# A change to a kernel

A Trainium2 kernel in raw Bass. Each change is traced through the code before it is run; then its result is given, and at the end why.

## The inputs

From the reference program:

~~~python
D_MODEL = 1024
BATCH = 1
SEQ = 128
DEPTH = 2
DEC_BATCH = 1
DEC_SEQ = 256
PAST_LEN = 128
GRID_W = 64
N_EVEN = (DEPTH + 1) // 2
N_ODD = DEPTH // 2
ROPE_THETA = 10000.0
Q_BLOCK = 128
EPS = 1e-6
DN_ALPHA = (2 * DEPTH) ** 0.25
DN_BETA = (8 * DEPTH) ** -0.25
H_A = 4
D_A = 64
H_B = 8
B_NOPE = 64
B_ROPE = 32
B_V = 64
B_QRANK = 256
B_KVRANK = 128
H_C = 8
G_C = 2
D_C = 64
H_D = 8
D_D = 64
NA_ROWS = 8
NA_COLS = 16
PEER_HEADS = 8
PEER_KEYS = 128
PEER_EXPERTS = PEER_KEYS * PEER_KEYS
PEER_DKEY = 256
PEER_TOPK = 16
PEER_CHUNK = 128
EVEN_SIZES = (H_A * 2 * D_A, H_A * 2 * D_A, H_A * 2 * D_A, B_QRANK, B_KVRANK, B_ROPE)
ODD_SIZES = (H_C * D_C, G_C * D_C, G_C * D_C, H_D * D_D, H_D * D_D, H_D * D_D)
EVEN_IN = 3 * H_A * 2 * D_A + B_QRANK + B_KVRANK + B_ROPE
ODD_IN = H_C * D_C + 2 * G_C * D_C + 3 * H_D * D_D
EVEN_MIX = H_A * 2 * D_A + H_B * B_V
ODD_MIX = H_C * D_C + H_D * D_D
kernel_name = 'hybrid_diffusion_prefix_step'
~~~

The reference program's inputs, by name, type and shape:

~~~text
x_prompt: float32 [1, 128, 1024]
x_sample: float32 [1, 256, 1024]
cache_a_k: float32 [1, 1, 128, 4, 2, 64]
cache_a_v: float32 [1, 1, 128, 4, 128]
cache_b_ckv: float32 [1, 1, 128, 128]
cache_b_kr: float32 [1, 1, 128, 32]
cache_c_k: float32 [1, 1, 128, 2, 64]
cache_c_v: float32 [1, 1, 128, 2, 64]
cache_d_k: float32 [1, 1, 128, 8, 64]
cache_d_v: float32 [1, 1, 128, 8, 64]
c: float32 [1, 1024]
c_ctx: float32 [1024]
w_mod: float32 [2, 1024, 6144]
b_mod: float32 [2, 6144]
ln1_g: float32 [2, 1024]
ln1_b: float32 [2, 1024]
ln2_g: float32 [2, 1024]
ln2_b: float32 [2, 1024]
ev_w_in: float32 [1, 1024, 1952]
ev_lam_q1: float32 [1, 64]
ev_lam_k1: float32 [1, 64]
ev_lam_q2: float32 [1, 64]
ev_lam_k2: float32 [1, 64]
ev_g_sub: float32 [1, 128]
ev_g_cq: float32 [1, 256]
ev_w_uq: float32 [1, 256, 768]
ev_g_ckv: float32 [1, 128]
ev_w_ukv: float32 [1, 128, 1024]
ev_w_out: float32 [1, 1024, 1024]
od_w_in: float32 [1, 1024, 2304]
od_g_qn: float32 [1, 64]
od_g_kn: float32 [1, 64]
od_rpb: float32 [1, 8, 15, 31]
od_w_out: float32 [1, 1024, 1024]
pk_w_q: float32 [2, 1024, 2048]
pk_k1: float32 [2, 128, 128]
pk_k2: float32 [2, 128, 128]
pk_u: float32 [2, 16384, 1024]
pk_v: float32 [2, 16384, 1024]
~~~

## The kernel

This version passes the check below. Parts that the changes do not touch are left out, as marked.

~~~python
from contextlib import ExitStack
import concourse.bass as bass
from concourse import mybir
F32 = mybir.dt.float32
U32 = mybir.dt.uint32
F32R = mybir.dt.float32r
F16 = mybir.dt.float16
ALU = mybir.AluOpType
ACT = mybir.ActivationFunctionType
AX = mybir.AxisListType
P = 128
D = 1024
KC = D // P
NT = 3
TOK = NT * P
# ... lines 16 to 20 left out
RING = 4
HEADS = 8
TOPK = 16
KEYS = 128
# ... lines 25 to 35 stand in the diff
IN_W = (1952, 2304)
MODS = LAYERS * 6 * KC
MOD_N = MODS * P
MOD_FIRST = 4
MOD_STAGES = {"mod_b": (4, 8), "mod_c": (12, 6), "mod_d": (18, 6)}
MOD_BATCHES = ((0, 16), (16, 56), (72, 24))
C_ID, C_IOTA, C_ONES, C_N = 0, 128, 256, 384
# ... lines 43 to 49 left out
A_VR = A_KR + 4 * 768
A_CA = A_VR + 4 * 512
A_CB = A_CA + 2 * 512
A_QT = A_CB + 256
A_KT = A_QT + 8 * TOK
A_P = A_KT + 8 * 512
A_PT = A_P + 2 * TOK
A_TMP = A_PT + 2 * TOK
A_TAB = A_TMP + 2048
A_MROW = A_TAB + T_N
# ... lines 60 to 66 stand in the diff
Q_TV = Q_IF + NT * 16 * 16
Q_TP = Q_TV + NT * 128
Q_AB = Q_TP + NT * 128
Q_ABF = Q_AB + 2 * NT * 128
Q_EQ = Q_ABF + 2 * NT * 128
Q_ID = Q_EQ + 2048
# ... lines 73 to 96 stand in the diff
    **dict.fromkeys(("gt_ps", "gt_evicted"), [4, 4, 4, 4]),
    **dict.fromkeys(("h_act", "xhi_act", "xlo_dve", "xlo_pool"), [3, 3, 3, 3]),
    **dict.fromkeys(("var", "std", "factors", "centred", "scaled"), [3, 3, 3, 3]),
    **dict.fromkeys(("qk_ps",), [16, 16, 10, 16]),
# ... lines 101 to 110 stand in the diff
    **dict.fromkeys(("s_ready",), [12, 12]),
    **dict.fromkeys(("pr_evicted",), [12, 15]),
    **dict.fromkeys(("o_turned", "oT_hi", "oT_ready"), [6, 6]),
    **dict.fromkeys(("it_ready", "pick_ps"), [3, 3]),
# ... lines 115 to 117 left out
def since(name, n):
    return sum(SIGNALS[name][:n])
def build(nc, a):
    ctx = ExitStack()
    with ctx:
        sems = {}
        def sem(name):
            if name not in sems:
                sems[name] = ctx.enter_context(nc.semaphore(name))
            return sems[name]
# ... lines 128 to 139 stand in the diff
        mod = sb("mod", MODS * 2)
        bmod = sb("bmod", MODS)
        cT = sb("cT", 16)
        cs = sb("cs", 16)
# ... lines 144 to 152 left out
        ss = sb("ss", 32)
        ss2 = sb("ss2", 32)
        ps = ctx.enter_context(nc.psum_tensor("ps", [P, 8, 512], F32))
        def ar(off, n):
            return arena[:, off:off + n]
        uq_w, ukv_w, ckvT = ar(A_KT, 1536), ar(A_KT + 1536, 1024), ar(A_KT + 2560, 512)
        cqT = ar(A_P, 2 * TOK)
        ident = const[:, C_ID:C_ID + 128]
# ... lines 161 to 167 stand in the diff
        def gate_room(n):
            return ar(Q_GT if n % 2 else A_GT, 2 * D).rearrange("p (c d) -> p c d", c=2)
        def norm_room(n):
            return ar(Q_LN if n % 2 else A_LN, 2 * D)
# ... lines 172 to 175 left out
        def f32(x):
            return x.bitcast(F32)
        slot = [ring[:, n * 1024:(n + 1) * 1024] for n in range(RING)]
        slot_hi = [ring_hi[:, n * 1024:(n + 1) * 1024] for n in range(RING)]
        slot_lo = [ring_lo[:, n * 1024:(n + 1) * 1024] for n in range(RING)]
        GL = ar(Q_GL, GLS * STOK).rearrange("p (s t) -> p s t", s=GLS)
        SW = ar(Q_SW, STOK)
        HP = ar(Q_HP, D)
        HSEL, GATEP, WSEL = (ar(Q_SEL + P * i, P) for i in range(3))
# ... lines 185 to 192 stand in the diff
        VR = ar(A_VR, 4 * 512).rearrange("p (b n) -> p b n", b=4)
        CA = ar(A_CA, 1024).rearrange("p (j n) -> p j n", j=2)
        CB = ar(A_CB, 256)
        QT = ar(A_QT, 8 * TOK).rearrange("p (j t) -> p j t", j=8)
# ... lines 197 to 202 left out
                return PR[:, t, c:c + n]
            return QR[:, t, c - 512:c - 512 + n] if l == 0 else PR[:, t, c + 256:c + 256 + n]
# ... lines 205 to 212 stand in the diff
        start, size, total = {}, {}, 0
        for l in range(LAYERS):
# ... lines 215 to 219 left out
        def turn_of(c):
            return c // RING + 1
# ... lines 222 to 228 stand in the diff
            split_turns.append(counts[c % RING])
        def split_turn(c):
            return split_turns[c]
        def u_chunk(l, b):
            c0 = start["uv", l]
# ... lines 234 to 240 stand in the diff
            return sem(f"slot_loaded{pos}")
        def wait_loaded(engine, c):
            engine.wait_ge(loaded(c % RING), 16 * (turn_of(c) + MOD_FIRST))
# ... lines 244 to 248 left out
        def mod_used(pos):
            return sem(f"mod_used{pos}")
        def hi_done(pos):
            return sem(f"slot_hi{pos}")
        def lo_done(pos):
            return sem(f"slot_lo{pos}")
        def used(pos):
            return sem(f"slot_used{pos}")
# ... lines 257 to 301 left out
        def _(sp):
            def load(c, src):
                pos = c % RING
                if c - RING in raw:
                    sp.wait_ge(used(pos), turn_of(c - RING))
                else:
                    sp.wait_ge(lo_done(pos), split_turn(c - RING))
                sp.dma_start(slot[pos], src).then_inc(loaded(pos), 16)
            def stream(stage, src, first=0, last=None):
                for c in range(first, src.shape[0] if last is None else last):
                    g = start[stage] + c
                    if g < RING:
                        sp.wait_ge(mod_used(g), MOD_FIRST)
                        sp.dma_start(slot[g], src[c]).then_inc(loaded(g), 16)
                    else:
                        load(g, src[c])
            def position_bias(n):
                r, h = n // HEADS, n % HEADS
                if n == 0:
                    sp.wait_ge(sem("skew"), 16)
# ... lines 322 to 324 left out
                sp.dma_start(dst, src).then_inc(sem("bias_in"), 16)
            for g in range(MOD_FIRST):
                for s in range(RING):
                    if g:
                        sp.wait_ge(mod_used(s), g)
                    sp.dma_start(slot[s], a["w_mod"][g * RING + s]).then_inc(loaded(s), 16)
            for l in range(LAYERS):
                stream(("in", l), a[f"w_in{l}"])
                for stage in (("mod_b", "mod_c"), ("mod_d",))[l]:
                    first, groups = MOD_STAGES[stage]
# ... lines 335 to 342 left out
                u, v = a["u"][l], a["v"][l]
                def store(b):
# ... lines 345 to 371 stand in the diff
        def _(pool):
            pool.dma_start(cT[:, :], a["cT"]).then_inc(sem("cT_in"), 16)
# ... lines 374 to 381 left out
            def store(dst, src, name):
                pool.dma_start(dst, src).then_inc(sem(name), 16)
            def low(c):
                pos = c % RING
                pool.wait_ge(hi_done(pos), split_turn(c))
                pool.tensor_tensor(slot_lo[pos], slot[pos], f32(slot_hi[pos]), ALU.subtract
                                   ).then_inc(lo_done(pos), 1)
            def split(first, last):
                for c in range(first, min(last, total)):
                    if c not in raw:
                        low(c)
            def ahead(stage, first=0, last=None):
                split(start[stage] + first + RING, start[stage] + (size[stage] if last is None else last) + RING)
            def features(n):
# ... lines 396 to 402 stand in the diff
                               ).then_inc(sem("ln_in"), 16)
            def norm_bias(n, t):
                pool.wait_ge(sem("scaled"), since("scaled", n) + t + 1)
                pool.tensor_tensor(Xv[:, t, :], Xv[:, t, :], norm_room(n)[:, D:2 * D], ALU.add
                                   ).then_inc(sem(f"x_ready{n + 1}"), 1)
            def gather(l, r):
                if r >= ROWS:
                    pool.wait_ge(sem("row_used"), since("row_used", l) + r - ROWS + 1)
                where, table = (ROWU, a["u_rows"]) if r < P else (ROWV, a["v_rows"])
                k = r % P
                pool.indirect_dma_start(row[r % ROWS], None, table, bass.IndirectOffsetOnAxis(where[:, k:k + 1], axis=0)
                                        ).then_inc(sem(f"row_in{r % ROWS}"), 16)
# ... lines 415 to 436 stand in the diff
            split(0, RING)
            for l in range(LAYERS):
# ... lines 439 to 465 left out
                if l == 0:
                    pool.dma_start(skew,
                                   a["rpb"].unsqueeze(1).to_broadcast([120, 64, 127])).then_inc(sem("skew"), 16)
# ... lines 469 to 476 left out
                first = start["q", l]
# ... lines 478 to 493 left out
        def _(pe):
            mm = pe.matmul
# ... lines 496 to 539 left out
            def gate(n, c, q, bank):
                pe.wait_ge(sem("diag"), since("diag", n) + c + 1)
                mm(ps[:, bank, :], ones, diag_room(n, c)[:, 512 * q:512 * q + 512], start=True, stop=True
                   ).then_inc(sem("gt_ps"), 1)
            def project(stage, width, columns, between=None):
                groups = (width + 511) // 512
                def share(g, q, t):
                    n = min(512, width - 512 * g)
                    pos = (start[stage] + 4 * g + q) % RING
# ... lines 549 to 583 left out
                pe.wait_ge(sem("xlo_dve"), since("xlo_dve", n) + t + 1)
                pe.wait_ge(sem("xlo_pool"), since("xlo_pool", n) + t + 1)
            def columns_of(c, out, first=0):
                pos = c % RING
                pe.wait_ge(lo_done(pos), split_turn(c))
                for k in range(KC):
                    r = slice(P * k, P * k + P)
                    ins = parts(out, (slot_hi[pos][:, r], slot_lo[pos][:, r]), (xh[:, k, first:], xl[:, k, first:]),
                                k == 0, k == KC - 1)
                ins.then_inc(used(pos), 1)
            def attention(l, g, mods=None):
                d, nk, kmap, _ = group(l, g)
# ... lines 596 to 612 left out
                for i in range(N + 3):
                    if i < N:
                        j, t = JOBS[i]
                        k0, kn = (0, P) if t == 0 else (P, TOK)
# ... lines 617 to 642 left out
            def latent():
# ... lines 644 to 667 left out
                for b in range(4):
                    for q in range(2):
                        pe.wait_ge(sem("up_ready"), n - 3)
                        mm(ps[:, 4 + n % 4, :], ckvT[:, P * b:P * b + P], ukv_w[:, 512 * q:512 * q + 512],
                           start=True, stop=True).then_inc(sem("up_ps"), 1)
                        n += 1
# ... lines 674 to 680 stand in the diff
                for c in range(17):
                    if c < 16:
# ... lines 683 to 697 left out
            def picks(l):
                pe.wait_ge(sem("s_ready"), since("s_ready", l) + 12)
# ... lines 700 to 775 stand in the diff
                n = 2 * l
# ... lines 777 to 807 left out
                project(("out", l), D, lambda t: pe.wait_ge(sem("oT_ready"), since("oT_ready", l) + 2 * t + 2),
# ... lines 809 to 815 left out
        def _(act):
            fn = act.activation
# ... lines 818 to 837 left out
            fn(lam[:, 2:4], lam[:, 0:2], ACT.Exp).then_inc(sem("lam_exp"), 1)
            def high(c):
                pos = c % RING
                wait_loaded(act, c)
                fn(slot_hi[pos], slot[pos], ACT.Copy).then_inc(hi_done(pos), 1)
            def done(c):
                act.wait_ge(used(c % RING), turn_of(c))
# ... lines 845 to 852 left out
            def features(n):
# ... lines 854 to 857 left out
                for t in range(NT):
# ... lines 859 to 870 stand in the diff
                   ).then_inc(sem("gt_evicted"), 1)
            def attention(l, g, mods=None):
                d, nk, kmap, scale = group(l, g)
                for n in range(1, 8 + nk, 2):
                    act.wait_ge(sem("qk_ps"), since("qk_ps", 2 * l + g) + n + 1)
                    if n < 8:
                        fn(QT[0:d, n, :], ps[0:d, 6 + n % 2, 0:TOK], ACT.Copy).then_inc(sem("qkT_act"), 1)
                        if (l, g) == (1, 0):
                            done(start["in", l] + size["in", l] - 4 + n // 2)
                    else:
                        fn(KT[0:d, n - 8, :], ps[0:d, 6 + n % 2, :], ACT.Copy).then_inc(sem("qkT_act"), 1)
                N = len(JOBS)
                biased = l == 1 and g == 1
                for i in range(N + 2):
                    if i < N:
                        j, t = JOBS[i]
                        kn = P if t == 0 else TOK
# ... lines 888 to 894 left out
                    if i >= 2:
                        m = i - 2
                        j, t = JOBS[m]
                        kn = P if t == 0 else TOK
# ... lines 899 to 901 left out
                        fn(PT[:, m % 2, 0:kn], ps[:, 2 + m % 2, 0:kn], ACT.Copy).then_inc(sem("pT_ready"), 1)
# ... lines 903 to 906 left out
            def root(dst, src, scale, wait, done, pieces=1):
                act.wait_ge(sem(wait), pieces)
                fn(dst, src, ACT.Sqrt, scale=scale, bias=epsc).then_inc(sem(done), 1)
            def queries(l):
                for q in range(2):
                    act.wait_ge(sem("hp_ps"), since("hp_ps", l) + q + 1)
                    fn(HP[:, 512 * q:512 * q + 512], ps[:, 4 + q, :], ACT.Copy).then_inc(sem("hp_ready"), 1)
                for c in range(17):
                    if c < 16:
                        g = start["q", l] + c
                        act.wait_ge(used(g % RING), turn_of(g))
                        if c >= 2:
                            act.wait_ge(sem("s_ps"), since("s_ps", l) + c - 1)
                        fn(ar(Q_QS, 2 * TOK)[:, TOK * (c % 2):TOK * (c % 2) + TOK], ps[:, 6 + c % 2, 0:TOK],
                           ACT.Copy).then_inc(sem("qs_ready"), 1)
                        done(g)
                    if c >= 1 and c % 4 == 0:
                        cg = c // 4 - 1
                        act.wait_ge(sem("s_ps"), since("s_ps", l) + 4 * cg + 4)
                        for t in range(NT):
                            o = Q_S + t * 2048 + 512 * cg
# ... lines 928 to 961 stand in the diff
                        exponents(1, P, STOK)
# ... lines 963 to 995 stand in the diff
            def deviation(n, t):
                act.wait_ge(sem("var"), since("var", n) + t + 1)
                fn(rstd[:, t:t + 1], mv[:, 2 * t + 1:2 * t + 2], ACT.Sqrt, bias=epsc).then_inc(sem("std"), 1)
# ... lines 999 to 1003 left out
            for l in range(LAYERS):
                n = 2 * l
                features(n)
                for g in range((IN_W[l] + 511) // 512):
# ... lines 1008 to 1012 left out
                    for t in range(NT):
                        if last and t < NT - 1:
                            act.wait_ge(sem("rows_ps"), since("rows_ps", n) + t + 1)
                        elif last:
                            c = start["in", l] + 4 * g + 3
                            act.wait_ge(used(c % RING), turn_of(c))
# ... lines 1019 to 1079 left out
        def _(dve):
            linked = [0]
            def link(ins):
                linked[0] += 1
                ins.then_inc(sem("dve_link"), 1)
                dve.wait_ge(sem("dve_link"), linked[0])
            tt, ts, stt = dve.tensor_tensor, dve.tensor_scalar, dve.scalar_tensor_tensor
# ... lines 1087 to 1119 left out
            def features(n):
                l, w = n // 2, n % 2
                if n:
                    dve.wait_ge(sem(f"state{(n - 1) // 2}"), 64)
                for t in range(NT):
# ... lines 1125 to 1136 stand in the diff
                    tt(diag_room(n, c).rearrange("p (k n) -> p k n", k=KC),
                       ident.unsqueeze(1).to_broadcast([P, KC, P]),
                       modv[:, l, 3 * w + 2, :, c:c + 1].to_broadcast([P, KC, P]), ALU.mult
                       ).then_inc(sem("diag"), 1)
            def out_columns(l):
                for b in range(6):
# ... lines 1143 to 1145 left out
                    tt(xl[:, 4 * q:4 * q + 4, r], ps[:, b, :].rearrange("p (k n) -> p k n", k=4),
                       f32(xh[:, 4 * q:4 * q + 4, r]), ALU.subtract).then_inc(sem("oT_ready"), 1)
            def norm(n):
# ... lines 1149 to 1153 left out
                def residual(t):
                    sampled = n % 2 == 0 or t > 0
                    if n % 2:
                        if t:
                            c = v_chunk(n // 2, KEYS - 1)
                            dve.wait_ge(used(c % RING), turn_of(c))
                    else:
                        c = start["out", n // 2]
                        if t == 0:
                            dve.wait_ge(used((c + 3) % RING), turn_of(c + 3))
                        if t < NT - 1:
                            dve.wait_ge(sem("rows_ps"), since("rows_ps", n + 1) + t + 1)
                        else:
                            dve.wait_ge(used((c + 7) % RING), turn_of(c + 7))
# ... lines 1168 to 1197 left out
            def rope(x, heads, half, cosv, sinv, done=None):
                tmp = TMP[:, 0:heads * 2 * half].rearrange("p (h n) -> p h n", h=heads)
                def over(v):
                    return v.unsqueeze(1).to_broadcast([P, heads, v.shape[-1]])
# ... lines 1202 to 1280 left out
            def attention(l, g):
                d, nk, kmap, scale = group(l, g)
# ... lines 1283 to 1297 left out
                for i in range(N + 3):
                    m = i - 3
                    if i < N:
                        j, t = JOBS[i]
                        kn = P if t == 0 else TOK
# ... lines 1303 to 1319 left out
                    if m >= 0:
                        j, t = JOBS[m]
                        c0, dv = out_cols(l, g, j)
# ... lines 1323 to 1339 left out
            def retrieve(l):
# ... lines 1341 to 1385 left out
                def pairs(first, last):
                    r, n = P * first, P * (last - first)
                    pos = ar(Q_TP + r, n).bitcast(U32)
# ... lines 1389 to 1412 left out
                first, second = ar(Q_ID, P), ar(Q_ID + NT * P, P)
# ... lines 1414 to 1417 left out
                dve.tensor_copy(ss[:, 24:25], ss[:, 0:1]).then_inc(sem("p_rows"), 1)
                winners(1, NT)
                gates(0, 0, 1, GATEP)
# ... lines 1421 to 1462 stand in the diff
                    row_in(k)
                    dve.tensor_tensor_reduce(row[k % ROWS], row[k % ROWS], HP, 1.0, 0.0, ALU.mult, ALU.add,
                                             HSEL[:, k:k + 1]).then_inc(sem("row_used"), 1)
# ... lines 1466 to 1468 left out
                def accumulate(k):
                    row_in(P + k)
                    x = row[(P + k) % ROWS]
                    if k:
                        dve.wait_ge(sem("row_used"), at["row_used"] + P + k)
# ... lines 1474 to 1518 stand in the diff
            for l in range(LAYERS):
                n = 2 * l
# ... lines 1521 to 1532 left out
def kernel(**inputs):
# ... lines 1534 to 1563 left out
    c0 = np.clip(qc - 8, 0, 48)
# ... lines 1565 to 1613 left out
~~~

## The check

Each version is built for the chip and then run in the instruction-level simulator with its race detector on. The run must end, and the outputs must be finite and agree with the reference within bounds. A version can fail by a data race, a semaphore race, a deadlock, NaN or inf, wrong values, a read of memory that it has not written, or a refusal by the build. The simulator fills memory that was never written with NaN and refuses most reads of bytes that still belong to an earlier tile. The race detector takes semaphore waits and drains, with what follows from them, as order. Queue order serves between TensorE's matmuls and transposes, except in the row-tile case below; on another engine it does not order a compute instruction's write after an earlier compute instruction's read, whatever the distance. It also counts as data races, when nothing orders them, two engines on one PSUM bank and 32-partition quadrant, reads included; two matmuls from different row tiles of one tiling mode into one bank and quadrant; and two Pool instructions in which different Q7 cores both read or both write the same 16 partitions, the cores being counted from each operand's start partition. A wait on an engine's compute instruction covers its earlier compute instructions. Most reads of SBUF or PSUM bytes last written under another tensor's name are refused, padding included.

## Change 1, to the kernel above

~~~diff
--- before.py
+++ after.py
@@ -25,11 +25,10 @@
 STOK = TOK - P
 QUARTER = 32
 PIECE = 8
-PAIRS = STOK // PIECE
-G_N = QUARTER * STOK
+PIECES = STOK // PIECE
 SPILL = 64
 PLAIN = 36
-HF_ROW = 3
+BUILT = 62
 ROWS = 6
 GLS = 4
 G_SCALE = 16384.0
@@ -60,7 +59,10 @@
 A_MCOL = A_MROW + 512
 A_N = A_MCOL + 512
 A_BIAS, A_SC = A_QR, A_QR + 4096
-Q_S = 0
+SLAB = 44096
+Q_G = SLAB - KEYS * STOK
+S_HI = 29760
+Q_S = Q_G
 Q_V = Q_S + NT * 16 * 128
 Q_I = Q_V + NT * 16 * 16
 Q_IF = Q_I + NT * 16 * 16
@@ -73,24 +75,25 @@
 Q_QS = Q_ID + 3 * NT * 128
 Q_W32 = Q_QS
 Q_KEYS = Q_QS + 2 * TOK
-assert A_CA <= Q_KEYS and Q_KEYS + 2 * KEYS <= A_QT
-Q_OA = 2 * G_N
+assert Q_KEYS + 2 * KEYS <= A_TAB and A_N <= S_HI
 OA_N = KEYS * PIECE // 2
-OB_N = QUARTER * PIECE
+Q_HFS = 0
+Q_HP = Q_HFS + KC * STOK
+Q_GL = Q_HP + D
+Q_SEL = Q_GL + GLS * STOK
+Q_ROWS = Q_SEL + 5 * P
+Q_HFP = Q_ROWS
+Q_OA = Q_ROWS
 Q_OB = Q_OA + 2 * OA_N
-Q_E2 = Q_OB + 2 * OB_N * 2
-Q_IOT = Q_E2 + OB_N
-Q_IT = Q_IOT + OA_N
-Q_SW = Q_IT + 2 * STOK
-Q_GL = Q_SW + STOK
-Q_HP = Q_GL + GLS * STOK
-Q_SEL = Q_HP + D
-Q_IOE = Q_SEL + 5 * P
-Q_ROWS = Q_IOE + KEYS // 2
-assert Q_KEYS + 2 * KEYS <= Q_OA
-ARENA = max(A_N, Q_ROWS + ROWS * D)
+Q_E2 = Q_OB + 4 * OA_N
+Q_IOT = Q_E2 + 2 * OA_N
+Q_IOE = Q_IOT + OA_N
+Q_IT = Q_IOE + KEYS // 2
+Q_LO = Q_IT + 3 * STOK // 2
+Q_SW = Q_LO + STOK
+assert Q_SW + STOK <= Q_G and Q_ROWS + ROWS * D <= Q_G
 A_GT, A_LN, A_DIAG, A_WORK = A_QT, A_KT, A_P, A_QT + 2 * D
-Q_GT, Q_LN, Q_DIAG, Q_WORK = 3 * D, 5 * D, 7 * D, Q_OA
+Q_GT, Q_LN, Q_DIAG, Q_WORK = Q_G, Q_G + 2 * D, Q_G + 4 * D, Q_G + 5 * D
 SIGNALS = {
     **dict.fromkeys(("h_turned",), [6, 6, 6, 6]),
     **dict.fromkeys(("diag",), [2, 2, 2, 2]),
@@ -101,10 +104,9 @@
     **dict.fromkeys(("qkT_dve", "qkT_act"), [8, 8, 5, 8]),
     **dict.fromkeys(("sc_ps", "p_ready", "pT_ready", "pT_ps", "o_ps", "o_ready", "mx"), [24, 24, 24, 24]),
     **dict.fromkeys(("rows_ps",), [2, 2, 2, 2]),
-    **dict.fromkeys(("g_ps", "g_ready", "oh_ready", "e2_ready"), [3 * PAIRS, 3 * PAIRS]),
+    **dict.fromkeys(("g_ps", "g_ready", "oh_ready", "e2_ready", "lo_ready"), [PIECES, PIECES]),
     **dict.fromkeys(("gelu", "w_ready"), [128, 128]),
     **dict.fromkeys(("row_used",), [256, 256]),
-    **dict.fromkeys(("summed",), [128, 128]),
     **dict.fromkeys(("hp_ps", "hp_ready"), [2, 2]),
     **dict.fromkeys(("p_rows", "p_dots", "p_gelu"), [1, 1]),
     **dict.fromkeys(("s_ps", "qs_ready"), [16, 16]),
@@ -128,12 +130,17 @@
         def sb(name, n):
             return ctx.enter_context(nc.sbuf_tensor(name, [P, n], F32))
         ring = sb("ring", RING * 1024)
-        arena = sb("arena", ARENA)
+        slab_at = nc.sbuf_base
+        arena = sb("arena", SLAB)
         X = sb("x", 3 * D)
         def sbr(name, n):
             return ctx.enter_context(nc.sbuf_tensor(name, [P, n], F32R))
-        ring_hi, ring_lo = sbr("ring_hi", RING * 1024), sbr("ring_lo", RING * 1024)
-        x_hi, x_lo = sbr("x_hi", KC * TOK), sbr("x_lo", KC * TOK)
+        def in_slab(name, first, n):
+            return nc.alloc_sbuf_tensor_at(name, [P, n], F32R, offset=slab_at + 4 * first)
+        ring_hi, ring_lo = (in_slab(name, S_HI + RING * 1024 * i, RING * 1024) for i, name in
+                            enumerate(("ring_hi", "ring_lo")))
+        x_hi, x_lo = (in_slab(name, S_HI + 2 * RING * 1024 + KC * TOK * i, KC * TOK) for i, name in
+                      enumerate(("x_hi", "x_lo")))
         cs_parts = sbr("silu_parts", KC * 4 + P)
         const = sb("const", C_N)
         rows = sb("rows", R_N)
@@ -161,7 +168,13 @@
         iota = const[:, C_IOTA:C_IOTA + 128]
         ones = const[:, C_ONES:C_ONES + 128]
         Xv = X[:, :].rearrange("p (t d) -> p t d", t=NT)
-        HFS = [ar(at, KC * TOK).rearrange("p (k t) -> p k t", k=KC) for at in (0, Q_ROWS + HF_ROW * D)]
+        HF = ar(0, KC * TOK).rearrange("p (k t) -> p k t", k=KC)
+        HFS = ar(Q_HFS, KC * STOK).rearrange("p (k t) -> p k t", k=KC)
+        HFP = ar(Q_HFP, KC * P).rearrange("p (k t) -> p k t", k=KC)
+        def modulated(n, k, kn, t):
+            if n % 2 == 0:
+                return HF[:, k:kn, P * t:P * t + P]
+            return HFS[:, k:kn, P * t - P:P * t] if t else HFP[:, k:kn, :]
         xh = x_hi[:, :].rearrange("p (k t) -> p k t", k=KC)
         xl = x_lo[:, :].rearrange("p (k t) -> p k t", k=KC)
         modv = mod[:, :].rearrange("p (c l j k) -> p l j k c", c=2, l=LAYERS, j=6)
@@ -185,8 +198,11 @@
         ROWU, ROWV = (ar(Q_SEL + P * i, P).bitcast(U32) for i in (3, 4))
         row = [ar(Q_ROWS + D * i, D) for i in range(ROWS)]
         OA = ar(Q_OA, 2 * OA_N).bitcast(F16).rearrange("p (b e t) -> p b e t", b=2, e=KEYS)
-        OB = ar(Q_OB, 4 * OB_N).bitcast(F16).rearrange("p (b j x) -> p b j x", b=2, j=2)
-        E2 = ar(Q_E2, OB_N).bitcast(F16)
+        OB = ar(Q_OB, 4 * OA_N).bitcast(F16).rearrange("p (b j t e) -> p b j t e", b=2, j=2, t=PIECE)
+        E2 = ar(Q_E2, 2 * OA_N).bitcast(F16).rearrange("p (b t e) -> p b t e", b=2, t=PIECE)
+        IOE = ar(Q_IOE, KEYS // 2).bitcast(F16)
+        LO32 = ar(Q_LO, STOK)
+        G = ar(Q_G, KEYS * STOK).rearrange("p (e t) -> p e t", e=KEYS)
         PR = ar(A_PR, 3 * 2304).rearrange("p (t n) -> p t n", t=NT)
         QR = ar(A_QR, 3 * 768).rearrange("p (t n) -> p t n", t=NT)
         KR = ar(A_KR, 4 * 768).rearrange("p (b h n) -> p b h n", b=4, h=8)
@@ -205,8 +221,7 @@
         BIAS = ar(A_BIAS, 4096).rearrange("p (t h n) -> p t h n", t=2, h=8)
         SC = ar(A_SC, 2 * TOK).rearrange("p (j t) -> p j t", j=2)
         IOT = ar(Q_IOT, OA_N).bitcast(F16).rearrange("p (e t) -> p e t", e=KEYS)
-        IOE = ar(Q_IOE, KEYS // 2).bitcast(F16)
-        IT16 = ar(Q_IT, 2 * STOK).bitcast(F16).rearrange("p (q t) -> p q t", q=4)
+        IT16 = ar(Q_IT, 3 * STOK // 2).bitcast(F16).rearrange("p (q t) -> p q t", q=3)
         MROW = ar(A_MROW, 512)
         ktab = ar(Q_KEYS, 2 * KEYS)
         lq = lambda j: ar(A_TMP + 256 + 64 * j, 64)
@@ -222,7 +237,7 @@
         raw = set()
         for l in range(LAYERS):
             c0 = start["uv", l]
-            raw.update(range(c0, c0 + PLAIN), range(c0 + SPILL, c0 + 2 * SPILL), range(c0 + 130, c0 + 256, 2), (c0 + 255,))
+            raw.update(range(c0, c0 + 2 * KEYS))
         split_turns, counts = [], [0] * RING
         for c in range(total):
             counts[c % RING] += c not in raw
@@ -234,7 +249,12 @@
             return c0 + b if b < SPILL else c0 + 128 if b == SPILL else c0 + 129 + 2 * (b - SPILL - 1)
         def v_chunk(l, b):
             c0 = start["uv", l]
-            return c0 + SPILL + b if b < SPILL else c0 + 255 if b == KEYS - 1 else c0 + 130 + 2 * (b - SPILL)
+            return c0 + SPILL + (b + GLS) % SPILL if b < SPILL else c0 + 255 if b == KEYS - 1 else c0 + 130 + 2 * (b - SPILL)
+        def pieces_of(b):
+            def due(b):
+                return PIECES * min(b, BUILT - PLAIN) // (BUILT - PLAIN)
+            return range(due(b - PLAIN), due(b - PLAIN + 1))
+        MIDDLE = [(b - GLS) % SPILL for b in range(SPILL)]
         def row_turn(l, r):
             return l * len(range(r % ROWS, 2 * P, ROWS)) + r // ROWS + 1
         def loaded(pos):
@@ -345,27 +365,21 @@
                     sp.wait_ge(sem("gelu"), since("gelu", l) + b + 1)
                     sp.dma_start(gl_dram[b], GL[:, b % GLS, :]).then_inc(sem(f"gl_stored{b % GLS}"), 16)
                 def fetch(b):
-                    if b < GLS:
-                        sp.wait_ge(sem(f"gl_stored{b}"), 16 * (SPILL // GLS) * (l + 1))
-                    else:
-                        c = v_chunk(l, b - GLS)
-                        sp.wait_ge(used(c % RING), turn_of(c))
+                    sp.wait_ge(sem(f"gl_stored{b % GLS}"), 16 * (SPILL // GLS - 1) * (l + 1))
                     sp.dma_start(GL[:, b % GLS, :], gl_dram[b]).then_inc(sem(f"gl_loaded{b % GLS}"), 16)
                 src_of = {u_chunk(l, b): u[b] for b in range(KEYS)}
                 src_of.update({v_chunk(l, b): v[b] for b in range(KEYS)})
                 c0 = start["uv", l]
-                for c in range(c0, c0 + 8):
+                for c in range(c0, c0 + RING):
                     load(c, src_of[c])
                 for b in range(SPILL):
-                    store(b)
-                    if b + 8 < SPILL + RING:
-                        load(c0 + b + 8, src_of[c0 + b + 8])
-                for b in range(GLS):
-                    fetch(b)
-                for b in range(SPILL):
-                    if b + GLS < SPILL:
-                        fetch(b + GLS)
-                    load(c0 + b + 68, src_of[c0 + b + 68])
+                    load(c0 + b + RING, src_of[c0 + b + RING])
+                    if b < SPILL - GLS:
+                        store(b)
+                for i in range(SPILL):
+                    load(c0 + SPILL + RING + i, src_of[c0 + SPILL + RING + i])
+                    if i < SPILL - GLS:
+                        fetch(MIDDLE[i + GLS])
                 for c in range(c0 + 132, c0 + 256):
                     load(c, src_of[c])
         @block.gpsimd
@@ -396,7 +410,7 @@
                 for t in range(NT):
                     pool.wait_ge(sem("xhi_act"), since("xhi_act", n) + t + 1)
                     r = slice(P * t, P * t + P)
-                    pool.tensor_tensor(xl[:, 4:8, r], HFS[n % 2][:, 4:8, r], f32(xh[:, 4:8, r]), ALU.subtract
+                    pool.tensor_tensor(xl[:, 4:8, r], modulated(n, 4, 8, t), f32(xh[:, 4:8, r]), ALU.subtract
                                        ).then_inc(sem("xlo_pool"), 1)
             def norm_rows(n):
                 pool.dma_start(norm_room(n), a["ln"][n:n + 1, :].rearrange("a n -> (a n)").partition_broadcast(P)
@@ -415,22 +429,10 @@
             def experts(l):
                 c0 = start["uv", l]
                 pool.wait_ge(sem("p_rows"), l + 1)
-                for r in range(HF_ROW):
-                    gather(l, r)
-                for b in range(PLAIN, PLAIN + RING):
-                    low(c0 + b)
-                pool.wait_ge(used((c0 + PLAIN - 1) % RING), turn_of(c0 + PLAIN - 1))
-                for r in range(HF_ROW, ROWS):
-                    gather(l, r)
-                r = ROWS
-                for b in range(PLAIN + RING, SPILL):
-                    low(c0 + b)
-                    for _ in range(2 if 2 * (b - RING - PLAIN) >= PAIRS else 1):
-                        gather(l, r)
-                        r += 1
-                for r in range(r, 2 * P):
-                    if r == 216:
-                        pool.wait_ge(sem("w_ready"), since("w_ready", l) + 3 * QUARTER)
+                pool.wait_ge(sem("g_ps"), since("g_ps", l) + PIECES)
+                for r in range(2 * P):
+                    if r == 200:
+                        pool.wait_ge(sem("w_ready"), since("w_ready", l) + QUARTER)
                         norm_rows(2 * l + 1)
                     gather(l, r)
                 split(c0 + 2 * KEYS, c0 + 2 * KEYS + RING)
@@ -674,7 +676,7 @@
             def prompt_rows(l):
                 for q in range(2):
                     for k in range(4):
-                        ins = pe.transpose(ps[:, 4 + q, P * k:P * k + P], HFS[1][:, 4 * q + k, 0:P], ident)
+                        ins = pe.transpose(ps[:, 4 + q, P * k:P * k + P], HFP[:, 4 * q + k, :], ident)
                     ins.then_inc(sem("hp_ps"), 1)
             def retrieve(l):
                 pe.wait_ge(sem("keys_in"), 16 * (l + 1))
@@ -700,76 +702,61 @@
                 pe.wait_ge(sem("picked"), since("picked", l) + 1)
                 for q in range(3):
                     for t in range(1, NT):
-                        ins = pe.transpose(ps[:, 2 + q, P * t - P:P * t],
+                        at = STOK * (q % 2) + P * t - P
+                        ins = pe.transpose(ps[:, 4 + q // 2, at:at + P],
                                            ar(Q_ID, 9 * 128)[:, 128 * (NT * q + t):128 * (NT * q + t) + 128], ident)
                     ins.then_inc(sem("pick_ps"), 1)
             def experts(l):
-                at = {name: since(name, l) for name in ("gelu", "w_ready", "g_ps", "g_ready", "oh_ready")}
+                at = {name: since(name, l) for name in ("gelu", "w_ready", "g_ready", "oh_ready", "lo_ready")}
                 def build(p):
                     pe.wait_ge(sem("oh_ready"), at["oh_ready"] + p + 1)
-                    if p < PAIRS:
-                        bank, width = p % 2, 2 * QUARTER
-                        if p >= 2:
-                            pe.wait_ge(sem("g_ready"), at["g_ready"] + p - 1)
-                    else:
-                        bank, width = 7, QUARTER
-                        pe.wait_ge(sem("g_ready"), at["g_ready"] + p)
-                    ob = OB[:, p % 2, :, 0:width * PIECE].rearrange("p j (t e) -> p j t e", e=width)
+                    pe.wait_ge(sem("lo_ready"), at["lo_ready"] + p + 1)
+                    if p >= 2:
+                        pe.wait_ge(sem("g_ready"), at["g_ready"] + p - 1)
                     for t in range(PIECE):
                         for j in range(2):
-                            ins = mm(ps[:, bank, width * t:width * t + width], OA[:, p % 2, :, t], ob[:, j, t, :],
-                                     start=(j == 0), stop=(j == 1))
+                            ins = mm(ps[:, 2 * (p % 2) + t // 4, P * (t % 4):P * (t % 4) + P], OA[:, p % 2, :, t],
+                                     OB[:, p % 2, j, t, :], start=(j == 0), stop=(j == 1))
                     ins.then_inc(sem("g_ps"), 1)
-                def hidden(b, bank):
+                def hidden(b):
                     if b >= 2:
                         pe.wait_ge(sem("gelu"), at["gelu"] + b - 1)
-                    if b >= PLAIN:
-                        columns_of(u_chunk(l, b), ps[:, bank, 0:STOK], P)
-                        return
                     c = u_chunk(l, b)
                     wait_loaded(pe, c)
                     for k in range(KC):
-                        ins = mm(ps[:, bank, 0:STOK], slot[c % RING][:, P * k:P * k + P], HFS[1][:, k, P:],
+                        ins = mm(ps[:, 6 + b % 2, 0:STOK], slot[c % RING][:, P * k:P * k + P], HFS[:, k, :],
                                  start=(k == 0), stop=(k == KC - 1))
                     ins.then_inc(used(c % RING), 1)
                 def outer(b):
                     c = v_chunk(l, b)
                     wait_loaded(pe, c)
-                    pe.wait_ge(sem("w_ready"), at["w_ready"] + b + 1)
+                    pe.wait_ge(sem("w_ready"), at["w_ready"] + (b + 1 if b >= SPILL else MIDDLE.index(b) + 1))
                     for t in range(1, NT):
                         for q in range(2):
                             ins = mm(ps[:, t + 3 * q, :], GL[:, b % GLS, P * t - P:P * t],
-                                     slot[c % RING][:, 512 * q:512 * q + 512], start=(b == 0), stop=(b == KEYS - 1),
+                                     slot[c % RING][:, 512 * q:512 * q + 512], start=(b == MIDDLE[0]), stop=(b == KEYS - 1),
                                      skip_group_check=True)
                     ins.then_inc(used(c % RING), 1)
                 for b in range(PLAIN):
-                    hidden(b, 6 + b % 2)
+                    hidden(b)
                 picks(l)
                 for b in range(PLAIN, SPILL):
-                    hidden(b, 6 + b % 2)
-                    if 2 * (b - PLAIN) < PAIRS:
-                        build(2 * (b - PLAIN))
-                        build(2 * (b - PLAIN) + 1)
+                    hidden(b)
+                    for p in pieces_of(b):
+                        build(p)
                 pe.wait_ge(sem("it_ready"), since("it_ready", l) + 3)
-                pe.wait_ge(sem("g_ready"), at["g_ready"] + PAIRS)
-                pe.wait_ge(sem("gelu"), at["gelu"] + SPILL)
-                for b in range(SPILL):
-                    if b >= QUARTER:
-                        build(PAIRS + b - QUARTER)
+                pe.wait_ge(sem("g_ready"), at["g_ready"] + PIECES)
+                for b in MIDDLE:
                     outer(b)
-                hidden(SPILL, 6)
+                hidden(SPILL)
                 for b in range(SPILL, KEYS):
                     if b + 1 < KEYS:
-                        hidden(b + 1, 6 - 6 * ((b + 1) % 2))
-                    if b < SPILL + QUARTER:
-                        build(2 * PAIRS + b - SPILL)
+                        hidden(b + 1)
                     m = b - KEYS + 4
                     if m >= 0:
-                        if m == 0:
-                            pe.wait_ge(sem("g_ready"), at["g_ready"] + 3 * PAIRS)
-                        else:
+                        if m:
                             pe.wait_ge(sem("gt_evicted"), since("gt_evicted", 2 * l + 1) + m)
-                        gate(2 * l + 1, m // 2, m % 2, 7)
+                        gate(2 * l + 1, m // 2, m % 2, 0)
                     outer(b)
             pe.wait_ge(sem("const_in"), 16)
             for l in range(LAYERS):
@@ -859,12 +846,12 @@
                     r = slice(P * t, P * t + P)
                     act.wait_ge(sem("h_turned"), since("h_turned", n) + 2 * t + 2)
                     for k in range(4):
-                        ins = fn(HFS[w][:, 4 + k, r], ps[:, 2 * t + 1, P * k:P * k + P], ACT.Identity,
+                        ins = fn(modulated(n, 4 + k, 5 + k, t)[:, 0, :], ps[:, 2 * t + 1, P * k:P * k + P], ACT.Identity,
                                  scale=modv[:, l, 3 * w + 1, 4 + k, COND[t]:COND[t] + 1],
                                  bias=modv[:, l, 3 * w, 4 + k, COND[t]:COND[t] + 1])
                     ins.then_inc(sem("h_act"), 1)
                     act.wait_ge(sem("h_act"), since("h_act", n) + t + 1)
-                    fn(xh[:, 4:8, r], HFS[w][:, 4:8, r], ACT.Copy).then_inc(sem("xhi_act"), 1)
+                    fn(xh[:, 4:8, r], modulated(n, 4, 8, t), ACT.Copy).then_inc(sem("xhi_act"), 1)
             def gate_row(n, m, bank):
                 act.wait_ge(sem("gt_ps"), since("gt_ps", n) + m + 1)
                 fn(gate_room(n)[:, m // 2, 512 * (m % 2):512 * (m % 2) + 512], ps[:, bank, :], ACT.Copy
@@ -928,34 +915,36 @@
                             fn(ar(o, 512), ps[:, t + 3 * (cg % 2), :], ACT.Copy
                                ).then_inc(sem("s_ready"), 1)
             def experts(l):
-                at = {name: since(name, l) for name in ("gelu", "w_ready", "g_ps", "g_ready")}
-                def gelu(b, bank):
+                at = {name: since(name, l) for name in ("g_ps", "e2_ready")}
+                def gelu(b):
                     c = u_chunk(l, b)
                     act.wait_ge(used(c % RING), turn_of(c))
                     if GLS <= b < SPILL:
-                        act.wait_ge(sem(f"gl_stored{b % GLS}"), 16 * (SPILL // GLS * l + b // GLS))
+                        act.wait_ge(sem(f"gl_stored{b % GLS}"), 16 * ((SPILL // GLS - 1) * l + b // GLS))
                     if b >= SPILL:
-                        c = v_chunk(l, b - GLS)
+                        c = start["uv", l] + 2 * SPILL - GLS + b - SPILL if b < SPILL + GLS else v_chunk(l, b - GLS)
                         act.wait_ge(used(c % RING), turn_of(c))
-                    fn(GL[:, b % GLS, :], ps[:, bank, 0:STOK], ACT.Gelu).then_inc(sem("gelu"), 1)
+                    fn(GL[:, b % GLS, :], ps[:, 6 + b % 2, 0:STOK], ACT.Gelu).then_inc(sem("gelu"), 1)
+                def low_products(p):
+                    act.wait_ge(sem("e2_ready"), at["e2_ready"] + p + 1)
+                    if p >= 2:
+                        act.wait_ge(sem("g_ps"), at["g_ps"] + p - 1)
+                    for t in range(PIECE):
+                        col = PIECE * p + t
+                        ins = fn(OB[:, p % 2, 1, t, :], E2[:, p % 2, t, :], ACT.Copy, scale=LO32[:, col:col + 1])
+                    ins.then_inc(sem("lo_ready"), 1)
                 def part(p):
                     act.wait_ge(sem("g_ps"), at["g_ps"] + p + 1)
-                    if p < PAIRS:
-                        bank, width, half = p % 2, 2 * QUARTER, 0
-                    else:
-                        bank, width, half = 7, QUARTER, p // PAIRS - 1
-                    gv = ar(G_N * half, width * STOK).rearrange("p (e t) -> p e t", e=width)
-                    col = PIECE * (p % PAIRS)
-                    fn(gv[:, :, col:col + PIECE],
-                       ps[:, bank, 0:PIECE * width].rearrange("p (t e) -> p e t", t=PIECE), ACT.Copy
-                       ).then_inc(sem("g_ready"), 1)
+                    for h in range(2):
+                        col = PIECE * p + 4 * h
+                        ins = fn(G[:, :, col:col + 4],
+                                 ps[:, 2 * (p % 2) + h, :].rearrange("p (t e) -> p e t", t=4), ACT.Copy)
+                    ins.then_inc(sem("g_ready"), 1)
                 def exponents(i, first, n):
                     act.wait_ge(sem("tv_ready"), since("tv_ready", l) + i + 1)
                     fn(ar(Q_TV + first, n), ar(Q_TV + first, n), ACT.Exp).then_inc(sem("tv_exp"), 1)
                 for b in range(SPILL):
-                    gelu(b, 6 + b % 2)
-                    if PLAIN <= b + RING < SPILL:
-                        high(u_chunk(l, b + RING))
+                    gelu(b)
                     if b == 12:
                         exponents(0, 0, P)
                     if b == 29:
@@ -963,33 +952,26 @@
                     if b == PLAIN - 1:
                         for q in range(3):
                             act.wait_ge(sem("pick_ps"), since("pick_ps", l) + q + 1)
-                            fn(IT16[:, q, :] if q < 2 else SW, ps[:, 2 + q, 0:STOK], ACT.Copy,
+                            at_q = STOK * (q % 2)
+                            fn(IT16[:, q, :] if q < 2 else SW, ps[:, 4 + q // 2, at_q:at_q + STOK], ACT.Copy,
                                scale=1.0 if q < 2 else G_SCALE).then_inc(sem("it_ready"), 1)
-                    if 0 <= 2 * (b - PLAIN) < PAIRS:
-                        part(2 * (b - PLAIN))
-                        part(2 * (b - PLAIN) + 1)
-                act.wait_ge(sem("w_ready"), at["w_ready"] + QUARTER)
-                for b in range(QUARTER, SPILL):
-                    part(PAIRS + b - QUARTER)
-                    if b == SPILL - 2:
-                        high(u_chunk(l, SPILL))
-                high(u_chunk(l, SPILL + 1))
-                gelu(SPILL, 6)
-                high(u_chunk(l, SPILL + 2))
-                act.wait_ge(sem("w_ready"), at["w_ready"] + 2 * QUARTER)
+                        low_products(0)
+                    if b >= PLAIN:
+                        for p in pieces_of(b):
+                            if p + 1 < PIECES:
+                                low_products(p + 1)
+                            part(p)
                 for b in range(SPILL, KEYS):
+                    if b == SPILL:
+                        gelu(b)
                     if b + 1 < KEYS:
-                        gelu(b + 1, 6 - 6 * ((b + 1) % 2))
-                    if b + 3 < KEYS:
-                        high(u_chunk(l, b + 3))
-                    if b < SPILL + QUARTER:
-                        part(2 * PAIRS + b - SPILL)
-                    if b == SPILL:
+                        gelu(b + 1)
+                    if b == SPILL + 18:
                         act.wait_ge(sem("p_dots"), l + 1)
                         fn(WSEL, HSEL, ACT.Gelu).then_inc(sem("p_gelu"), 1)
                     m = b - KEYS + 4
                     if m >= 0:
-                        gate_row(2 * l + 1, m, 7)
+                        gate_row(2 * l + 1, m, 0)
                 for c in range(start["uv", l] + 2 * KEYS - RING, start["uv", l] + 2 * KEYS):
                     done(c)
             epsc = lam[:, 5:6]
@@ -1125,12 +1107,12 @@
                     r = slice(P * t, P * t + P)
                     dve.wait_ge(sem("h_turned"), since("h_turned", n) + 2 * t + 1)
                     for k in range(4):
-                        ins = ts(HFS[w][:, k, r], ps[:, 2 * t, P * k:P * k + P],
+                        ins = ts(modulated(n, k, k + 1, t)[:, 0, :], ps[:, 2 * t, P * k:P * k + P],
                                  modv[:, l, 3 * w + 1, k, COND[t]:COND[t] + 1],
                                  modv[:, l, 3 * w, k, COND[t]:COND[t] + 1], ALU.mult, ALU.add)
                     link(ins)
-                    link(dve.tensor_copy(xh[:, 0:4, r], HFS[w][:, 0:4, r]))
-                    tt(xl[:, 0:4, r], HFS[w][:, 0:4, r], f32(xh[:, 0:4, r]), ALU.subtract).then_inc(sem("xlo_dve"), 1)
+                    link(dve.tensor_copy(xh[:, 0:4, r], modulated(n, 0, 4, t)))
+                    tt(xl[:, 0:4, r], modulated(n, 0, 4, t), f32(xh[:, 0:4, r]), ALU.subtract).then_inc(sem("xlo_dve"), 1)
             def diagonals(n):
                 l, w = n // 2, n % 2
                 for c in range(2):
@@ -1421,42 +1403,31 @@
                 pairs(1, NT)
                 gates(1, 1, NT, ar(Q_ID + 7 * P, STOK)).then_inc(sem("picked"), 1)
             def experts(l):
-                at = {name: since(name, l) for name in ("gelu", "w_ready", "g_ps", "oh_ready", "e2_ready", "row_used",
-                                                         "summed")}
+                at = {name: since(name, l) for name in ("gelu", "w_ready", "g_ps", "lo_ready", "e2_ready", "row_used")}
                 dve.wait_ge(sem("it_ready"), since("it_ready", l) + 3)
                 link(dve.tensor_copy(IT16[:, 2, :], SW))
-                link(tt(IT16[:, 3, :], SW, IT16[:, 2, :], ALU.subtract))
+                link(tt(LO32, SW, IT16[:, 2, :], ALU.subtract))
                 def one_hots(p):
-                    width = 2 * QUARTER if p < PAIRS else QUARTER
-                    e0 = 0 if p < PAIRS else QUARTER * (p // PAIRS + 1)
-                    col = PIECE * (p % PAIRS)
-                    def it(q, n):
-                        return IT16[:, q, col:col + PIECE].unsqueeze(2).to_broadcast([P, PIECE, n])
-                    ob = OB[:, p % 2, :, 0:width * PIECE].rearrange("p j (t e) -> p j t e", e=width)
-                    e2 = E2[:, 0:width * PIECE].rearrange("p (t e) -> p t e", e=width)
-                    if p:
-                        dve.wait_ge(sem("oh_ready"), at["oh_ready"] + p)
-                    tt(e2, it(1, width), IOE[:, e0:e0 + width].unsqueeze(1).to_broadcast([P, PIECE, width]), ALU.is_equal
+                    col = slice(PIECE * p, PIECE * p + PIECE)
+                    def over(q):
+                        return IT16[:, q, col].unsqueeze(2).to_broadcast([P, PIECE, KEYS])
+                    if p >= 2:
+                        dve.wait_ge(sem("lo_ready"), at["lo_ready"] + p - 1)
+                    tt(E2[:, p % 2], over(1), IOE.unsqueeze(1).to_broadcast([P, PIECE, KEYS]), ALU.is_equal
                        ).then_inc(sem("e2_ready"), 1)
                     if p >= 2:
                         dve.wait_ge(sem("g_ps"), at["g_ps"] + p - 1)
-                    tt(OA[:, p % 2], IT16[:, 0, col:col + PIECE].unsqueeze(1).to_broadcast([P, KEYS, PIECE]), IOT[:, :, :],
+                    tt(OA[:, p % 2], IT16[:, 0, col].unsqueeze(1).to_broadcast([P, KEYS, PIECE]), IOT[:, :, :],
                        ALU.is_equal)
                     dve.wait_ge(sem("e2_ready"), at["e2_ready"] + p + 1)
-                    tt(ob[:, 0], e2, it(2, width), ALU.mult)
-                    tt(ob[:, 1], e2, it(3, width), ALU.mult).then_inc(sem("oh_ready"), 1)
+                    tt(OB[:, p % 2, 0], E2[:, p % 2], over(2), ALU.mult).then_inc(sem("oh_ready"), 1)
                 def product(b):
-                    if b < SPILL:
-                        dve.wait_ge(sem(f"gl_loaded{b % GLS}"), 16 * (SPILL // GLS * l + b // GLS + 1))
+                    if b < SPILL - GLS:
+                        dve.wait_ge(sem(f"gl_loaded{b % GLS}"), 16 * ((SPILL // GLS - 1) * l + b // GLS + 1))
                     else:
                         dve.wait_ge(sem("gelu"), at["gelu"] + b + 1)
                     w = GL[:, b % GLS, :]
-                    g0 = (0, 1, 0, 1)[b // QUARTER] * G_N + STOK * (b % QUARTER)
-                    stt(w, w, 1.0 / G_SCALE, ar(g0, STOK), ALU.mult, ALU.mult).then_inc(sem("w_ready"), 1)
-                def low(c):
-                    pos = c % RING
-                    dve.wait_ge(hi_done(pos), split_turn(c))
-                    tt(slot_lo[pos], slot[pos], f32(slot_hi[pos]), ALU.subtract).then_inc(lo_done(pos), 1)
+                    stt(w, w, 1.0 / G_SCALE, G[:, b, :], ALU.mult, ALU.mult).then_inc(sem("w_ready"), 1)
                 def row_in(r):
                     dve.wait_ge(sem(f"row_in{r % ROWS}"), 16 * row_turn(l, r))
                 def dot(k):
@@ -1474,45 +1445,31 @@
                         stt(HP, x, WSEL[:, k:k + 1], HP, ALU.mult, ALU.add).then_inc(sem("row_used"), 1)
                     else:
                         ts(HP, x, WSEL[:, 0:1], None, ALU.mult).then_inc(sem("row_used"), 1)
-                dots = 0
-                for b in range(PLAIN, SPILL):
-                    more = 2 * (b - PLAIN) < PAIRS
-                    if more:
-                        one_hots(2 * (b - PLAIN))
-                        one_hots(2 * (b - PLAIN) + 1)
-                    for _ in range(1 if more else 2):
+                for p in range(PIECES):
+                    one_hots(p)
+                dve.wait_ge(sem("g_ready"), since("g_ready", l) + PIECES)
+                dots, sums = 0, 0
+                product(MIDDLE[0])
+                for i in range(SPILL):
+                    if i + 1 < SPILL:
+                        product(MIDDLE[i + 1])
+                    while dots < 83 * (i + 1) // SPILL:
                         dot(dots)
                         dots += 1
-                early = dots
-                dve.wait_ge(sem("g_ready"), since("g_ready", l) + PAIRS)
-                product(0)
-                for b in range(SPILL):
-                    if b + 1 < SPILL:
-                        product(b + 1)
-                    if b + 1 >= QUARTER:
-                        one_hots(PAIRS + b + 1 - QUARTER)
-                    while dots < early + (P - early) * (b + 1) // SPILL:
-                        dot(dots)
-                        dots += 1
-                dve.wait_ge(sem("row_used"), at["row_used"] + P)
-                dve.tensor_copy(ss[:, 25:26], HSEL[:, P - 1:P]).then_inc(sem("p_dots"), 1)
-                for b in (SPILL, SPILL + 1):
-                    low(u_chunk(l, b))
-                dve.wait_ge(sem("g_ready"), since("g_ready", l) + 2 * PAIRS)
-                sums = 0
                 for b in range(SPILL, KEYS):
-                    if b == SPILL + QUARTER:
-                        dve.wait_ge(sem("g_ready"), since("g_ready", l) + 3 * PAIRS)
                     product(b)
-                    if b + 2 < KEYS:
-                        low(u_chunk(l, b + 2))
-                    if b + 1 < SPILL + QUARTER:
-                        one_hots(2 * PAIRS + b + 1 - SPILL)
                     if b == SPILL + QUARTER:
                         diagonals(2 * l + 1)
-                    if b == SPILL + 1:
+                    for _ in range(3):
+                        if dots < P:
+                            dot(dots)
+                            dots += 1
+                            if dots == P:
+                                dve.wait_ge(sem("row_used"), at["row_used"] + P)
+                                dve.tensor_copy(ss[:, 25:26], HSEL[:, P - 1:P]).then_inc(sem("p_dots"), 1)
+                    if b == SPILL + 19:
                         weigh()
-                    while b >= SPILL + 1 and sums < P and 62 * sums < P * (b - SPILL):
+                    while b >= SPILL + 19 and sums < P and 43 * sums < P * (b - SPILL - 18):
                         accumulate(sums)
                         sums += 1
                 dve.wait_ge(sem("row_used"), at["row_used"] + 2 * P)
~~~

### Trace

**Step 1. Hunks in order.**
- Constants: `PIECES = STOK // PIECE` = 32 and `BUILT = 62` are new; `HF_ROW` and `G_N` go.
- Layout: one slab of 44096 words. `Q_G` = 44096 − 32768 = 11328, `Q_S = Q_G`, `S_HI` = 29760. HFS, HP, GL, SEL and ROWS/OA move to the bottom.
- SIGNALS: `lo_ready` added, `summed` dropped, build counts become 32.
- Allocation: `ring_hi`, `ring_lo`, `x_hi`, `x_lo` placed inside the slab.
- Views: `HF`, `HFS`, `HFP`, `modulated`, `OB`, `E2`, `LO32`, `G`, `IT16` with three planes.
- `raw` takes in all uv chunks; `v_chunk` is rotated by GLS; `pieces_of` and `MIDDLE` are new.
- SP: loads, stores and fetches reordered.
- Pool: the splits leave `experts`; gathers start after all builds.
- PE: picks in banks 4 and 5, builds in 0 to 3, hidden in 6 and 7, gates in 0.
- ACT: `low_products`, and two copies per `part`.
- DVE: `one_hots` over 128 keys, products in MIDDLE order, dots and sums rescheduled.

**Step 2. Slab arithmetic.** HFS 0..2048, HP 2048..3072, GL 3072..4096, SEL 4096..4736, OA 4736..5760, OB 5760..7808, E2 7808..8832, IOT 8832..9344, IOE 9344..9408, IT 9408..9792, LO 9792..10048, SW 10048..10304. ROWS ends at 4736 + 6144 = 10880. Both ends are below 11328. The high tensors span 29760 + 8192 + 6144 = 44096, exactly SLAB. The geometry holds.

**Step 3. Does G collide with the split tensors it overlays?** G's key rows from 72 up lie on `ring_hi` and the rest. The first write is `part(0)`, after `g_ps`; PE issues `build(0)` after every `columns_of` of the queries, and a wait on PE covers its earlier instructions. All uv chunks are raw, so nothing writes slot_hi or slot_lo in between. Afterwards ACT passes `done(c)` for the last four uv chunks, including outer(127), which waited for w_ready 128. G is read as arena, written as arena. The later writers of hi and lo are partly left out, but that chain covers ACT.

**Step 4. SP order and GL slots.** b=0: `load(c0+4)` waits for hidden(0), then store(0) waits gelu 1. b=59: store(59) is the last; each slot gets 15 stores. gelu(60) waits for 16·(15l+15), which matches. In the middle, i=0: `load(c0+68)` waits for used of chunk c0+64, which is v of MIDDLE[0]=60 in slot 0; then fetch(MIDDLE[4]=0) writes slot 0. i=59 fetches 59 into slot 3, after outer(MIDDLE[59]=55), also slot 3. product(0) waits 16·(15l+1). For b=64, gelu waits on chunk c0+124, v of MIDDLE[60]=56, slot 0; b=67 waits on c0+127. Slots and counts agree.

**Step 5. Build pipeline, deadlock and same-engine reuse.** `pieces_of(36)` is range(0,1), `pieces_of(61)` ends at 32. ACT does low_products(0), then low_products(1), then part(0). low_products(1) needs only e2_ready 2, whose write at p=1 has no lo_ready wait. p=2: DVE waits lo_ready 1, writes E2[0]; its own reader of E2[0] at p=0 is covered, since at p=1 DVE waited for e2_ready 2, an instruction after that reader. OA and OB plane 0 at p=2 follow g_ps 1. ACT's plane 1 waits for the same count. p=31: PE waits g_ready 30. No cycle appears. `IT16[:, 2]` and `LO32` are written with `link` before use.

**Step 6. Build banks.** Piece p uses banks 2(p%2) and 2(p%2)+1; eight tokens of 128 columns fill two banks. ACT's `part(p)` reads after `g_ps` p+1, and PE returns to the pair after g_ready p−1. Outer uses banks 1, 2, 4, 5 after all 32 are ready. Gate uses bank 0, and m>0 waits for eviction. These are separated.

**Step 7. The picks' banks.** Old code put q in bank 2+q, three separate banks. New code:
`at = STOK * (q % 2) + P * t - P`, `ps[:, 4 + q // 2, at:at + P]`.
- q=0: bank 4, columns 0..256, then `ins.then_inc(sem("pick_ps"), 1)`.
- q=1: bank 4, columns 256..512, again an increment.
- q=2: bank 5, columns 0..256.

ACT at b=35: `act.wait_ge(sem("pick_ps"), since("pick_ps", l) + q + 1)`, then reads `ps[:, 4 + q // 2, at_q:at_q + STOK]`. For q=0 it waits for count 1 and reads bank 4, columns 0..256.

Does anything hold PE's q=1 transposes until that read ends, or hold the read until they end? In PE's loop nothing stands between q=0's increment and q=1's first transpose; the only waits, `s_ready` and `picked`, are before the loop. ACT's count 1 is met by q=0 alone. PE's wait for `it_ready` comes much later, before the outers. So PE writes bank 4 while ACT may read bank 4, on all 128 partitions. The columns are disjoint, but the Trainium skill's PSUM page says collisions go by bank and quadrant, not address, so disjoint columns do not help. This pair is unordered on every schedule.

**Step 8. Rows over OA to SW.** Pool waits g_ps 32 before the first gather. That covers DVE's one-hots and ACT's low products through oh_ready and lo_ready. `HFP` shares the place with OA; its transposes precede the picks on PE, and `it_ready` follows them. Closed.

**Step 9. Norm room reuse.** norm_rows waits w_ready 32; MIDDLE's first 32 are 60..63 and 0..27, and Q_LN covers keys 8..15. Closed. Q_DIAG to Q_WORK is only D words, while two diagonals are D words each; `diag_room` and the users of the work room are left out, so a possible overlap stays undecided.

**Step 10. Dots and sums.** Middle phase gives 83 dots; three per b finish 128 at b=78. p_dots arrives there; ACT waits at b=82, DVE weighs at b=83. Pool's wait at r=200 needs w_ready 32, long met. No hang.

**Step 11. Weighing.** The bank 4 pair of step 7 follows from fully printed lines and occurs in layer 0 at the first picks, before any G value is used. The diagonal and work overlap is only possible. Values, counts and deadlock checks closed. The forecast is a reported PSUM bank conflict between PE's q=1 transposes and ACT's q=0 copy.

Verdict before the run: it fails with a data race (chance of passing: 7 in 100).

### Result

The version failed with a data race.

~~~text
PsumBankConflict: PSUM bank conflict (core 0): Activation READ(ps) and the earlier PE WRITE(ps) both use PSUM bank 4, partitions 0-31, and nothing orders them: the earlier instruction is PE instruction #1916 and engine Activation is only synchronized with PE instructions through #1914.
Prior Instruction I-6878 :  PE Matmult out=[dt.float32@ps_set+2432:[[4096, 128], [1, 128]]] in=[dt.float32@const_set:[[384, 128], [1, 128]], dt.float32@arena_set+24768:[[44096, 128], [1, 128]]] start_tensor_calc=True stop_tensor_calc=True is_transpose=True tile_size=(128, 128) tile_position=(0, 0)  update:S[pick_ps]++1
Current Instruction I-14741 : ACT Activation wait:S[pick_ps]>=1 out=[dt.float16@arena_set+18816:[[88192, 128], [1, 256]]] in=[dt.float32@ps_set+2048:[[4096, 128], [1, 256]], 0, 1, 0] func=ActivationFunctionType.Copy  update:S[it_ready]++1
~~~

## Trying a fix

Step 7 found this fault. The message's PE #1916 is the q=1 pick transpose into `ps` bank 4 from column 256, and ACT's q=0 copy, holding `pick_ps`>=1, reaches only #1914. The repair here places that copy after both groups of bank 4.

~~~diff
--- before.py
+++ after.py
@@ -952,5 +952,5 @@
                     if b == PLAIN - 1:
                         for q in range(3):
-                            act.wait_ge(sem("pick_ps"), since("pick_ps", l) + q + 1)
+                            act.wait_ge(sem("pick_ps"), since("pick_ps", l) + 3)
                             at_q = STOK * (q % 2)
                             fn(IT16[:, q, :] if q < 2 else SW, ps[:, 4 + q // 2, at_q:at_q + STOK], ACT.Copy,
~~~

Waiting for all 3 counts of `pick_ps` puts every transpose into banks 4 and 5 before ACT's first copy. PE's picks need nothing from those copies, so no deadlock appears, and 3 is exactly the layer's total. PE's next writes to banks 4 and 5 follow `it_ready`. Builds and gates have separate banks or waits. The remaining risk is a fault in the large layout change, such as the diagonal and work rooms, whose definitions are left out. Chance of passing: 70 in 100.

The patched version passed the check.

The run confirms that with count 3 the bank 4 conflict is gone; the patched version was not run on a chip. The patch cures the fault with more order than needed: count 2 would do for q=0 and q=1. It gives up the overlap of ACT's copies with PE's picks. The cause's "from column 256" is wrong for #1916: ps+2432 is column 384, so t=2. The forecast's diagonal and work rooms rest on left-out lines.

## Why change 1 failed

The deciding rule, stated by the Trainium skill's PSUM page and applied by the check, is that two engines on one bank and 32-partition quadrant need an order, even at disjoint columns. Before change 1, `2 + q` gave each count of `pick_ps` its own bank.

A chip would be exposed too: that page reports PSUM_COLLISION and mostly wrong read data when accesses overlap. The overlap here was not run on a chip.

The trace in hindsight. The forecast of the trace was right, and step 7 decided it. Step 1 is false in "the splits leave `experts`": only the `low` loops leave, and `split(c0 + 2 * KEYS, c0 + 2 * KEYS + RING)` stays. Step 3 rested partly on left-out writers. Step 9's doubt about `Q_DIAG` and `Q_WORK` rests on the left-out `diag_room`; the patched version keeps both offsets and passed, which settles it for the check only.

To carry over. When PSUM results with one semaphore count each are packed into a shared bank, check whether the first count releases a reader on another engine while TensorE still writes the next result into the same bank and 32-partition quadrant; disjoint columns give no protection.
